# A change to a kernel

A Trainium2 kernel in Tile. Each change is traced through the code before it is run; then its result is given, and at the end why.

## The inputs

From the reference program:

~~~python
D_MODEL = 1024
BATCH = 1
SEQ = 1024
DEPTH = 2
N_MIXERS = 2
N_A = (DEPTH + 1) // 2
N_B = DEPTH // 2
N_META = 16
EXPAND = 2
E_CONV = EXPAND * D_MODEL
CONV_WIDTH = 3
E_MLSTM = EXPAND * D_MODEL
N_HEADS = 4
DV = E_MLSTM // N_HEADS
DK = DV // 2
QK = N_HEADS * DK
CHUNK = 64
RMS_EPS = 1e-6
kernel_name = "hybrid_shortconv_mlstm_interleaved"
_drawn_inputs = setup_inputs
def setup_inputs(seed: int = 0) -> dict:
    key = jax.random.key(seed)
    ks = jax.random.split(key, 12)
    f32 = jnp.float32
    x = jax.random.normal(ks[0], (BATCH, SEQ, D_MODEL), f32)
    meta_tokens = jax.random.normal(ks[1], (N_META, D_MODEL), f32)
    norm_w = 1.0 + 0.05 * jax.random.normal(ks[2], (DEPTH, D_MODEL), f32)
    conv_in_w = jax.random.normal(ks[3], (N_A, D_MODEL, 4 * E_CONV), f32) * D_MODEL ** -0.5
    conv_w = jax.random.normal(ks[4], (N_A, CONV_WIDTH, E_CONV), f32) * CONV_WIDTH ** -0.5
    conv_out_w = jax.random.normal(ks[5], (N_A, E_CONV, D_MODEL), f32) * E_CONV ** -0.5
    n_in = 2 * QK + 3 * E_MLSTM + 2 * N_HEADS
    mlstm_in_w = jax.random.normal(ks[6], (N_B, D_MODEL, n_in), f32) * D_MODEL ** -0.5
    i_bias = 0.1 * jax.random.normal(ks[7], (N_B, N_HEADS), f32)
    f_bias = jnp.linspace(3.0, 6.0, N_HEADS, dtype=f32)[None, :] + 0.1 * jax.random.normal(ks[8], (N_B, N_HEADS), f32)
    mlstm_gate_b = jnp.concatenate([i_bias, f_bias], axis=-1)
    mlstm_head_norm_w = 1.0 + 0.05 * jax.random.normal(ks[9], (N_B, E_MLSTM), f32)
    mlstm_out_w = jax.random.normal(ks[10], (N_B, E_MLSTM, D_MODEL), f32) * E_MLSTM ** -0.5
    final_norm_w = 1.0 + 0.05 * jax.random.normal(ks[11], (D_MODEL,), f32)
    return {"x": x, "meta_tokens": meta_tokens, "norm_w": norm_w, "conv_in_w": conv_in_w,
            "conv_w": conv_w, "conv_out_w": conv_out_w, "mlstm_in_w": mlstm_in_w,
            "mlstm_gate_b": mlstm_gate_b, "mlstm_head_norm_w": mlstm_head_norm_w,
            "mlstm_out_w": mlstm_out_w, "final_norm_w": final_norm_w}
def setup_inputs(seed=0):
    import zlib
    import numpy as np
    out = dict(_drawn_inputs(seed))
    spreads = {}
    factors = {'mlstm_head_norm_w': 4.128}
    for name, (base, spread) in spreads.items():
        noise = np.random.default_rng([zlib.crc32(name.encode()), seed]).standard_normal(out[name].shape)
        drawn = base * np.exp(spread * noise) if base else spread * noise
        out[name] = __import__('jax').numpy.asarray(drawn.astype(out[name].dtype))
    for name, factor in factors.items():
        out[name] = (out[name] * factor).astype(out[name].dtype)
    return out
~~~

## The kernel

This version passes the check below. Parts that the changes do not touch are left out, as marked.

~~~python
from contextlib import ExitStack
from copy import copy
from functools import partial
import concourse.bass as bass
import concourse.tile as tile
from concourse import bass_isa, mybir
from concourse._compat import with_exitstack
F32 = mybir.dt.float32
F16 = mybir.dt.float16
I32 = mybir.dt.int32
AF = mybir.ActivationFunctionType
ALU = mybir.AluOpType
AX = mybir.AxisListType
PSUM = bass.MemoryType.PSUM
# ... lines 15 to 42 left out
def trunk(ctx, tc, hx, wci, wco, wqk, wv, woz, wg, wmo, cw, nw, gb, hnw, fnw, out):
# ... lines 44 to 46 left out
    wraw = ctx.enter_context(tc.tile_pool(name="wraw", bufs=3))
# ... lines 48 to 51 left out
    spreading = {}
    class Largest:
        def __init__(self, mx, name, k=1):
# ... lines 55 to 59 left out
            for i in range(k):
                if "psum" in spreading:
                    t = spreading["psum"](f"all_{name}_{i}")[:, :P]
                    nc.tensor.matmul(t, mx[:, i : i + 1].broadcast_to([P, P]), ident, start=True, stop=True)
                else:
                    row = bounce.tile([1, P], F32, tag="row", name=f"row_{name}_{i}")
                    nc.sync.dma_start(row.rearrange("o (p n) -> (o p) n", n=1), mx[:, i : i + 1])
                    t = spreading["pool"].tile([P, P], F32, tag="all", name=f"all_{name}_{i}")
# ... lines 68 to 93 left out
    def split(dst, raw, s, eng=None, only=("hi", "lo")):
# ... lines 95 to 109 left out
        def put(self, raw, names, tag, only=("hi", "lo")):
# ... lines 111 to 120 left out
                r = self.raws[i] if self.raws else wraw.tile([P, 2, 512], F32, tag="raw", name=f"r{i}_{self.name}")
# ... lines 122 to 188 left out
            raw = wraw.tile([P, 2, 512], F32, tag="raw", name=f"raw_{self.name}")[:, 0, :]
# ... lines 190 to 321 left out
    with tc.tile_pool(name="rise", bufs=1, space=PSUM) as p:
# ... lines 323 to 333 left out
    spreading["pool"] = l0.enter_context(tc.tile_pool(name="largest", bufs=3, side="right", reuse_waits="tile"))
# ... lines 335 to 349 left out
        def __init__(self, tmp, acc, n, blocks, name, sums=None):
# ... lines 351 to 368 left out
                row = self.r[:n, b : b + 1].broadcast_to([n, P])
                ends = [b * n] + [x for x in (512,) if b * n < x < (b + 1) * n] + [(b + 1) * n]
                for lo, hi in zip(ends, ends[1:]):
                    mm(self.acc[:, lo:hi], row, ident[:n, lo - b * n : hi - b * n], lo // 512 not in self.banks, hi in (512, run.stop * n))
                    self.banks.add(lo // 512)
            return self.acc[:, run.start * n : run.stop * n]
        def beside(self, acc):
            other = copy(self)
            other.acc, other.banks = acc, set()
            return other
        def back(self, rs=None):
            at = self.spread()
            rs = self.tmp.tile([P, self.n * self.blocks], F32, name=f"rs_{self.name}") if rs is None else rs
            nc.scalar.copy(rs, at)
            return rs
    class Normed:
        def __init__(self, pool, i, cols, name, spare=None):
            self.i, self.cols = i, cols
            n = cols[0].stop - cols[0].start
            self.rooms = tiles = [pool.tile([P, 2, 2, 2, n], F32, name=f"u32_{name}_{r}") for r in range(2)]
            self.quarters = [[t[:, kh, :, nh, :] for kh in range(2) for nh in range(2)] for t in tiles]
            self.spare = spare or [pool.tile([P, 2, n], F32, name=f"spare_{name}_{r}") for r in range(2)]
        def tiles(self, x, gs):
            for r in gs:
                for k in range(2):
                    kt = 4 * (x // 2) + 2 * r + k
                    yield self.quarters[r][x][:, k], h[:, kt, self.cols[x % 2]], nws[self.i][:, kt : kt + 1]
        def gain(self, x, gs=(0, 1)):
            for q, hv, w in self.tiles(x, gs):
                nc.scalar.activation(q, hv, AF.Identity, scale=w)
        def scale(self, x, rs, gs=(0, 1), eng=None):
            for q, hv, w in self.tiles(x, gs):
                if eng:
                    eng.tensor_tensor(out=q, in0=q, in1=rs, op=ALU.mult)
                else:
                    nc.vector.scalar_tensor_tensor(out=q, in0=hv, scalar=w, in1=rs, op0=ALU.mult, op1=ALU.mult)
    class Squares:
        def __init__(self, pool, w, name):
            self.pool, self.w, self.name = pool, w, name
            self.room = pool.tile([P, 2, 2, w], F32, name=f"ssq_{name}")
            self.sums, self.terms = [None, None], [[], []]
            self.quarters, self.squares = [], []
        def square(self):
            nh, hv = self.quarters.pop(0)
            if self.sums[nh] is not None:
                sq = self.pool.tile([P, 2, self.w], F32, tag="sq", name=f"sq_{self.name}", bufs=3)
                self.squares.append((nh, sq))
            else:
                self.sums[nh] = sq = self.room[:, nh]
                self.terms[nh].append(sq)
            nc.scalar.activation(sq, hv, AF.Square)
        def add(self, eng):
            nh, sq = self.squares.pop(0)
            o = self.sums[nh]
            eng.tensor_tensor(out=o, in0=o, in1=sq, op=ALU.add)
        def total(self, rstd, nh):
            blocks = rstd.blocks // 2
            terms = self.terms[nh] + [sq for n, sq in self.squares if n == nh]
            self.terms[nh], self.squares = [], [x for x in self.squares if x[0] != nh]
            return [partial(rstd.add, t[:, m, b * rstd.n : (b + 1) * rstd.n], (nh * blocks + b,), False) for t in terms for m in range(2) for b in range(blocks)]
    def pool(stack, name, **kw):
        return stack.enter_context(tc.tile_pool(name=name, reuse_waits="tile", **{"bufs": 1, **kw}))
    cw_sb = const.tile([P, NJ, 3], F32, name="cw_sb")
    nc.sync.dma_start(cw_sb, cw)
    gb_sb = const.tile([64, 1], F32, name="gb_sb")
    nc.sync.dma_start(gb_sb, gb)
    hnw_sb = const.tile([P, NJ], F32, name="hnw_sb")
    nc.sync.dma_start(hnw_sb, hnw)
    fnw_sb = const.tile([P, KT], F32, name="fnw_sb")
    nc.sync.dma_start(fnw_sb, fnw)
    ps0, ahead = ExitStack(), ExitStack()
    with l0:
        psum = pool(ps0, "ps0", bufs=4, space=PSUM)
        cpp = pool(l0, "cp0", bufs=4, side="right")
        t0 = ExitStack()
        ub_b = pool(t0, "ub0b")
        QW = TH // 2
        def v2(t):
            return t.rearrange("p (c n) -> p c n", c=2)
        def acc_tile(name):
            return psum.tile([P, 2, 512], F32, tag="acc", name=name)
        def flat(t):
            return t.rearrange("p c n -> p (c n)")
        def spans(acc):
            return [(acc[:, c, :QW], slice(c * QW, (c + 1) * QW)) for c in range(2)]
        def used(acc):
            return acc[:, :, :QW]
        uo0 = [[tuple(p.tile([P, 2, TH], F16, name=f"u0_{r}_{x}_{i}") for x in ("hi", "lo")) for i in range(len(OPS))] for r, p in enumerate((kept_pool, ub_b))]
        cols = [slice(0, TH), slice(TH, TOK)]
        row = pool(t0, "row0")
        cx = row.tile([P, 2 + TOK], F32, name="cx")
        nc.vector.memset(cx[:, 0:2], 0.0)
        cxr = cx[:, 2:].rearrange("p (a n) -> p a n", a=2)
        def row_tile(tag, name):
            return row.tile([P, 2, TH], F32, tag=tag, name=name)
        def copy_out(acc, ds, tag, name):
            t = cpp.tile([P, 528], F32, tag="cp", name=f"{tag}_{name}")[:, :TH]
            nc.scalar.activation(v2(t), used(acc), AF.Identity, scale=ds)
            return t
        with ExitStack() as n0:
            nt = pool(n0, "nt0")
            b12 = tuple(nt.tile([P, 4, TH], F16, name=f"b12_{x}") for x in ("hi", "lo"))
            u32 = Normed(nt, 0, cols, "a")
            u = Operands(
                [
                    (q, {"B12": pair(b12, slice(None), slice(2 * r, 2 * r + 2)), **dict(zip(OPS, uo0[r]))})
                    for r, q in enumerate(u32.quarters)
                ],
                u32.spare,
            )
            rstds = [Rstd(nt, flat(acc_tile(f"psn{nh}")), TH // 5, 5, f"a{nh}") for nh in range(2)]
            held = [u32.quarters[kt % 2][kt // 4 * 2 + 1][:, kt // 2 % 2] for kt in range(KT)]
            def squares(nh, kts):
                for kt in kts:
                    nc.scalar.activation(held[kt], h[:, kt, cols[nh]], AF.Square)
            def plus(a, b, eng=None):
                (eng or nc.vector).tensor_tensor(out=held[b], in0=held[a], in1=held[b], op=ALU.add)
            def total(nh, kts):
                for kt in kts:
                    rstds[nh].add(held[kt], range(5), kt == KT - 1)
            def product(name, *terms):
                acc = acc_tile(f"{name}_xc0")
                for n, (a, b) in enumerate(terms):
                    feed(
                        spans(acc), lambda kt: pair(unit.ops[a], slice(None), slice(kt * P, (kt + 1) * P)),
                        lambda kt, c: pair(u.dst[kt // 2][b], slice(None), kt % 2, c), 4, n == 0,
                    )
                return acc
            with by_hand(mybir.EngineType.PE):
                for kt in range(0, KT, 2):
                    squares(0, (kt, kt + 1))
                    plus(kt, kt + 1)
                    if kt == 2:
                        plus(1, 3)
                    if kt > 0:
                        total(0, (kt + 1,))
                step()
                for kt in range(KT):
                    nc.sync.dma_start(h[:, kt, TH:], hx[:, kt, TH:])
                rstds[0].root()
                squares(1, range(4))
                step()
                plus(0, 1, nc.gpsimd)
                rs0 = rstds[0].back()
                u32.scale(0, rs0, (0,))
                squares(1, (4, 5))
                step()
                plus(2, 3, nc.gpsimd)
                total(1, (1, 3))
                plus(4, 5, nc.gpsimd)
                u32.gain(2, (1,))
                squares(1, (6, 7))
                u32.scale(0, rs0, (1,))
                plus(6, 7)
                u32.scale(2, rs0, (1,), nc.gpsimd)
                total(1, (5, 7))
                step()
                u.hi("P1", 0)
                rstds[1].root()
                u.lo("P1", 0)
                u.hi("P2", 2, (1,))
                rs1 = rstds[1].back()
            with by_hand():
                u.lo("P2", 2, (1,), nc.gpsimd)
                u32.scale(2, rs0, (0,))
                u.hi("P2", 2, (0,))
                u.lo("P2", 2, (0,))
                step()
                unit = take("xc0")
                xt = row_tile("xz", "x_0")
                c11 = product("c11", ("P1", "P1"), ("P2", "P2"))
                c21 = product("c21", ("A21", "P1"), ("P4", "P2"))
                u32.gain(3)
                u32.scale(3, rs1, eng=nc.gpsimd)
                u32.scale(1, rs1)
                u.hi("B12", 1)
                u.lo("B12", 1)
                u.hi("P3", 3)
                u.lo("P3", 3)
                c22 = product("c22", ("A21", "B12"), ("P4", "P3"))
                c12 = product("c12", ("P1", "B12"), ("P2", "P3"))
                nc.scalar.activation(v2(xt[:, 0]), used(c11), AF.Identity, scale=unit.ds)
                step()
                u.t1()
                nc.vector.scalar_tensor_tensor(out=v2(cxr[:, 0]), in0=used(c21), scalar=unit.ds, in1=v2(xt[:, 0]), op0=ALU.mult, op1=ALU.mult)
                u.t2()
                u.t3(nc.gpsimd)
                step()
                u.hi("P6", 4)
                u.lo("P6", 4)
                step()
                u.hi("P5", 0)
                u.lo("P5", 0)
                c2 = copy_out(c22, unit.ds, "c2", "xc0")
                nc.scalar.activation(v2(xt[:, 1]), used(c12), AF.Identity, scale=unit.ds)
                nc.gpsimd.tensor_tensor(out=cxr[:, 1], in0=c2, in1=xt[:, 1], op=ALU.mult)
                u.t4(nc.gpsimd)
                u.hi("P7", 1)
                u.lo("P7", 1)
                step()
                step()
                u.hi("P4", 2)
                u.lo("P4", 2)
        tmp = pool(t0, "tmp0")
        gt = tuple(tmp.tile([P, 7, 2, TH], F16, name=f"g_{x}") for x in ("hi", "lo"))
        def project(name, on11, on12, on21, on22):
            unit = take(name)
            ops = unit.ops
            ds = unit.ds
            step()
            step()
            def run(x, acc, fresh):
                i = OPS.index(x)
                feed(spans(acc), lambda kt: pair(ops[x], slice(None), slice(kt * P, (kt + 1) * P)), lambda kt, c: pair(uo0[kt // 2][i], slice(None), kt % 2, c), 4, fresh)
            x = acc_tile(f"x_{name}")
            w = acc_tile(f"w_{name}")
            run("P1", x, True)
            p1 = copy_out(x, ds, "p1", name)
            run("P2", w, True)
            on11(w, ds, p1)
            step()
            run("P6", x, False)
            u2 = copy_out(x, ds, "u2", name)
            run("P5", w, True)
            p5 = copy_out(w, ds, "p5", name)
            step()
            run("P7", x, False)
            u3 = copy_out(x, ds, "u3", name)
            nc.gpsimd.tensor_tensor(out=u3, in0=u3, in1=p5, op=ALU.add)
            on22(u3)
            run("P3", w, False)
            on12(w, ds, u2)
            step()
            run("P4", x, False)
            on21(x, ds)
        def axpy(dst, acc, ds, addend):
            nc.vector.scalar_tensor_tensor(out=v2(dst), in0=used(acc), scalar=ds, in1=v2(addend), op0=ALU.mult, op1=ALU.add)
        def conv_tile(j, g, between):
            if j > 0:
                xt = row_tile("xz", f"x_{j}")
                c2 = []
                project(
                    f"xc{j}",
                    lambda acc, ds, p: axpy(xt[:, 0], acc, ds, p),
                    lambda acc, ds, p: (
                        axpy(xt[:, 1], acc, ds, p),
                        nc.gpsimd.tensor_tensor(out=cxr[:, 1], in0=c2[0], in1=xt[:, 1], op=ALU.mult),
                    ),
                    lambda acc, ds: nc.vector.scalar_tensor_tensor(out=v2(cxr[:, 0]), in0=used(acc), scalar=ds, in1=v2(xt[:, 0]), op0=ALU.mult, op1=ALU.mult),
                    lambda t: c2.append(t),
                )
            between()
            if j == NJ - 1:
                for un in range(2):
                    units[f"co3_{un}"].largest()
            yh = row_tile("y", f"y_{j}")
            y = yh.rearrange("p a n -> p (a n)")
            nc.scalar.activation(y, cx[:, 2:], AF.Identity, scale=cw_sb[:, j, 2:3])
            for k in (1, 2):
                nc.vector.scalar_tensor_tensor(out=y, in0=cx[:, 2 - k : 2 - k + TOK], scalar=cw_sb[:, j, 2 - k : 3 - k], in1=y, op0=ALU.mult, op1=ALU.add)
            zt = row_tile("xz", f"z_{j}")
            b2 = []
            def gate(i, acc, ds, p):
                axpy(zt[:, i], acc, ds, p)
                nc.scalar.activation(zt[:, i], zt[:, i], AF.Silu)
                nc.gpsimd.tensor_tensor(out=yh[:, i], in0=yh[:, i], in1=zt[:, i], op=ALU.mult)
                if i == 1:
                    nc.gpsimd.tensor_tensor(out=g[:, 1], in0=b2[0], in1=yh[:, 1], op=ALU.mult)
            project(
                f"zb{j}",
                lambda acc, ds, p: gate(0, acc, ds, p),
                lambda acc, ds, p: gate(1, acc, ds, p),
                lambda acc, ds: nc.vector.scalar_tensor_tensor(out=v2(g[:, 0]), in0=used(acc), scalar=ds, in1=v2(yh[:, 0]), op0=ALU.mult, op1=ALU.mult),
                lambda t: b2.append(t),
            )
        class Lane:
            def __init__(self, ops, new, pieces, quarter):
                self.ops, self.new, self.pieces, self.quarter = ops, new, pieces, quarter
        def add_product(name, groups, inv_g, copies, hook=None, direct_in=None, order=None):
            by_products = isinstance(inv_g, dict)
            taken = {}
            for un, gi in order or [(un, gi) for un in range(2) for gi in range(len(groups))]:
                lanes = groups[gi]
                if un not in taken:
                    unit = units.pop(f"{name}_{un}") if by_products else take(f"{name}_{un}")
                    taken[un] = unit.ops, None if by_products else times(unit.inv, inv_g, f"ds_{name}_{un}")
# ... lines 655 to 691 left out
                run("P1", lanes, x, True)
                via_copy(lanes, x, 0, 0, "p1")
                done("P1")
                run("P2", lanes, w, True)
                direct(lanes, w, 0, 0)
                done("P2", (0, 0))
                run("P6", lanes, x, False)
                via_copy(lanes, x, 0, 1, "u2")
                done("P6")
                if len(lanes) == 1 and not order:
                    w = tiles("v")
                run("P5", lanes, w, True)
                direct(lanes, w, 1, 1)
                done("P5")
                run("P7", lanes, x, False)
                via_copy(lanes, x, 1, 1, "u3")
                done("P7", (1, 1))
                run("P3", lanes, w, False)
                direct(lanes, w, 0, 1)
                done("P3", (0, 1))
                run("P4", lanes, x, False)
                direct(lanes, x, 1, 0)
                done("P4", (1, 0))
        def whole_lane(ops, m):
            return Lane(
                ops, lambda name: used(acc_tile(name)),
                lambda acc: [[(acc[:, c], m, slice(c * QW, (c + 1) * QW), True) for c in range(2)]],
                lambda un, mh, nh: v2(h[:, mh * 4 + un * 2 + m, cols[nh]]),
            )
        def part_lane(ops, split):
            n = split[0].stop - split[0].start
            return Lane(
                ops, lambda name: acc_tile(name)[:, :, :n],
                lambda acc: [[(acc[:, m], m, slice(None), True)] for m in range(2)],
                lambda un, mh, nh: h[:, mh * 4 + un * 2 : mh * 4 + un * 2 + 2, split[nh]],
            )
        def copy_two(acc, ds, name):
            n = acc.shape[2]
            t = cpp.tile([P, 528], F32, tag="cp", name=name)[:, : 2 * n].rearrange("p (a n) -> p a n", a=2)
            nc.scalar.activation(t, acc, AF.Identity, scale=ds)
            return t
        def ops_in(t):
            return {x: pair(t, slice(None), i) for i, x in enumerate(OPS)}
        part_ops = [{x: pair(uo0[0][i], slice(None), slice(None), c) for i, x in enumerate(OPS)} for c in (slice(0, 264), slice(264, 520))]
        def conv_out(G, inv_g):
            add_product(f"co{G}", [[whole_lane(ops_in(gt), m) for m in range(2)]], inv_g, copy_two)
        def group_ops(G, g32, mxg):
            s, inv = block_scale(mxg, WT, f"g{G}")
            if G == 3:
                flat = g32.rearrange("p e a n -> p e (a n)")
                for cs, ops in zip(SPLIT0, part_ops):
                    moving_ops([([flat[:, 2 * kh : 2 * kh + 2, c] for kh in range(2) for c in cs], ops)], s, nc.gpsimd)
            else:
                moving_ops([([g32[:, 2 * kh : 2 * kh + 2, i, :] for kh in range(2) for i in range(2)], ops_in(gt))], s)
            return inv
        pending = None
        invs = {}
        def between():
            if pending is not None:
                invs[pending[0]] = group_ops(*pending)
        for j in range(NJ):
            jj = j % 4
            if jj == 0:
                g_new = tmp.tile([P, 4, 2, TH], F32, tag="g32", name=f"g32_{j}")
                m_new = small.tile([P, 4], F32, tag="mxg", name=f"mxg_{j}", bufs=2)
            if j == NJ - 1:
                early = pool(ahead, "ahead", side="right")
                for un in range(2):
                    unit = units[f"co3_{un}"]
                    unit.raws = [early.tile([P, 2, 512], F32, name=f"early_{un}_{i}") for i in range(2)]
                    unit.load()
            conv_tile(j, g_new[:, jj], between)
            absmax(m_new[:, jj : jj + 1], g_new[:, jj].rearrange("p a n -> p (a n)"))
            if pending is not None:
                G = pending[0]
                pending = None
                if G < 2:
                    conv_out(G, invs[G])
            if jj == 3:
                pending = (j // 4, g_new, m_new)
        between()
        conv_out(2, invs[2])
        t0.close()
        l1 = ExitStack()
        ctx.push(l1)
        ub = pool(l1, "ub1")
        uo = tuple(ub.tile([P, 7, 4, HALF], F16, name=f"u1_{x}") for x in ("hi", "lo"))
        um = ub.tile([P, KT, 48], F16, name="um")
        nc.gpsimd.memset(um, 0.0)
        u_ops = {x: pair(uo, slice(None), i) for i, x in enumerate(OPS)}
        meta = slice(0, NMETA)
        halves = [slice(NMETA, NMETA + HALF), slice(NMETA + HALF, TOK)]
        free = [t for ops in uo0[0] for t in ops]
        def kept_tile(dtype=F16, n=TOK):
            t = free.pop().rearrange("p a n -> p (a n)")
            return (t.bitcast(F32) if dtype == F32 else t)[:, :n]
        kt_ = tuple([kept_tile() for _ in range(2)] for _ in range(2))
        qt = tuple([kept_tile(n=SEQ) for _ in range(2)] for _ in range(2))
        qd = {c: kept_tile(F32, 2 * CHUNK).rearrange("p (a n) -> p a n", a=2) for c in range(1, NC)}
        spots = [kept_tile(F32, TOK // 2) for _ in range(3)]
        w_tiles = [t[:, :HALF] for t in spots]
        def kept_at(which, mh, nh):
            t, off = {"k": (kt_, NMETA), "q": (qt, 0)}[which]
            return tuple(x[mh][:, off + nh * HALF : off + (nh + 1) * HALF] for x in t)
        qkv = const.tile([P, 1], F32, name="qkv")
        nc.vector.memset(qkv, QKV_SCALE)
        def keep(dst, t, eng=None):
            nc.scalar.copy(dst[0], t)
            (eng or nc.gpsimd).tensor_tensor(out=dst[1], in0=t, in1=dst[0], op=ALU.subtract)
        def keep_acc(dst, acc):
            nc.scalar.activation(dst[0], acc, AF.Copy, scale=QKV_SCALE)
            nc.vector.scalar_tensor_tensor(out=dst[1], in0=acc, scalar=QKV_SCALE, in1=dst[0], op0=ALU.mult, op1=ALU.subtract)
        def plain(ops, mh, kt, sl=slice(0, P)):
            x = (("P1", "P2"), ("A21", "P4"))[mh][kt // 4]
            o = (kt % 4) * P
            return pair(ops[x], slice(None), slice(o + sl.start, o + sl.stop))
        def meta_products(ops, pm, opened=False):
            for mh in range(2):
                for kt in range(KT):
                    w = plain(ops, mh, kt)
                    first, last = mh == 0 and kt == 0, mh == 1 and kt == KT - 1
                    mm(pm[:, mh * 48 : (mh + 1) * 48], w[0], um[:, kt, :], first and not opened, False)
                    mm(pm[:, mh * 48 : mh * 48 + NMETA], w[1], um[:, kt, 0:NMETA], False, last)
        def meta_keys(pm, name):
            pm = pm.rearrange("p (m n) -> p m n", m=2)
            k32 = small.tile([P, 2, NMETA], F32, tag="k32", name=name, bufs=2)
            nc.scalar.activation(k32, pm[:, :, 32:48], AF.Identity, scale=qkv)
            nc.vector.scalar_tensor_tensor(out=k32, in0=pm[:, :, 0:NMETA], scalar=qkv, in1=k32, op0=ALU.mult, op1=ALU.add)
            for mh in range(2):
                keep(tuple(x[mh][:, :NMETA] for x in kt_), k32[:, mh])
        dram = l1.enter_context(tc.tile_pool(name="dram1", bufs=1, space=DRAM))
        e_d = dram.tile([NH, TOK], F32, name="e_d")
        m_d = dram.tile([NH, TOK], F32, name="m_d")
        i_d = dram.tile([NH, TOK], F32, name="i_d")
        blocks = [(NMETA + b * P, P) for b in range(8)] + [(0, NMETA)]
        acol, wcol, decay = (
            spots[2][:, start : start + a * n].rearrange("p (a n) -> p a n", a=a)
            for start, a, n in ((CHUNK + P, 9, NH), (CHUNK + P + 9 * NH, 9, NH), (CHUNK + P + 18 * NH, NH, NC - 2))
        )
        def decays(hd, room):
            dec = room[:, : SEQ - CHUNK].rearrange("p (c n) -> p c n", c=NC - 1)
            nc.sync.dma_start(room[:, : SEQ - CHUNK], i_d[hd : hd + 1, NMETA + CHUNK :].partition_broadcast(P))
            return dec
        def room(x):
            t = uo[0][:, OPS.index(x)]
            return t[:, 0:2], t[:, 2:4]
        units["co3_1"].rooms = {"a": room("P7"), "b": room("P4"), "c": room("P3"), "d": room("P6")}
        ds3 = {}
        for un in range(2):
            unit = units[f"co3_{un}"]
            if un == 0:
                ready("co3_0")
            else:
                unit.scales()
                for i in range(4):
                    unit.sum(i)
                unit.operands("a")
                unit.operands("d")
            ds = times(unit.inv, invs[3], f"ds_co3_{un}")
            for part in range(2):
                ds3[un, part] = ds
        ahead.close()
        g_unit = take("g")
        dsg = times(g_unit.inv, inv_u[1], "dsg")
        nt = pool(l0, "nt1", side="right")
        sqs = [Squares(nt, 264 - 8 * part, f"b{part}") for part in range(2)]
# ... lines 858 to 867 left out
        rstds, rs, at = [None, None], [None, None], [None, None]
# ... lines 869 to 872 left out
        def totals(part, nh, then=None, behind=0):
            if rstds[part] is None:
                rstds[part] = Rstd(nt, flat(acc_tile(f"psm{part}")), (88, 128)[part], (6, 4)[part], f"b{part}")
# ... lines 876 to 932 left out
        with by_hand(mybir.EngineType.PE):
# ... lines 934 to 937 left out
            acc = {x: acc_tile(f"{x}0") for x in "qk"}
            pg = acc_tile("pg")
# ... lines 940 to 1024 left out
            v_unit.largest()
            rows = [t.rearrange("p a b c n -> p (a b c n)") for t in u32.rooms]
            left = [t[:, 3 * TOK :] for t in rows]
            rows = [t[:, i * TOK : (i + 1) * TOK] for t in rows for i in range(3)]
            gate, real = sqs[0].room.rearrange("p a b n -> p (a b n)")[: 32 + NH, :TOK], slice(NMETA, TOK)
            m, e_row, logf, b, i_row = (rows[i][:NH] for i in (0, 1, 3, 4, 5))
            ga = rows[3][32 : 32 + NH]
            zero, ne = rs[1][:NH, : CHUNK + NMETA], left[0][:NH, :NC]
            for cols, src in ((real, pg.rearrange("p c n -> p (c n)")), (meta, pgm)):
                nc.scalar.activation(gate[:, cols], src[: 32 + NH], AF.Identity, scale=dsg[: 32 + NH], bias=gb_sb[: 32 + NH])
                nc.vector.scalar_tensor_tensor(out=gate[:, cols], in0=src[64 : 96 + NH], scalar=dsg[: 32 + NH], in1=gate[:, cols], op0=ALU.mult, op1=ALU.add)
            logi, gf = gate[:NH], gate[32 : 32 + NH]
            u.hi("P4", 2)
            u.lo("P4", 2, eng=pool_)
            nc.scalar.activation(ga, gf, AF.Abs)
            run("q", "P3", 1)
            km = rstds[1].acc[:, 512 + 128 : 512 + 128 + 96]
            meta_products(k_unit.ops, km, True)
            nc.scalar.activation(ga, ga, AF.Exp, scale=-1.0)
            table(AF.Ln)
            nc.vector.memset(zero, 0.0)
            v_unit.scales()
            v_unit.sum(0)
            v_unit.sum(1)
            run("k", "P6", 0)
            copy_acc("k", 0, of["k", 0, 1])
            nc.scalar.activation(ga, ga, AF.Ln, bias=1.0)
            table(AF.Exp)
            axpy("k", 1, of["k", 0, 1])
            nc.vector.scalar_tensor_tensor(out=logf, in0=gf, scalar=0.0, in1=ga, op0=ALU.min, op1=ALU.subtract)
            nc.vector.tensor_tensor_scan(out=m, data0=logf, data1=logi, initial=0.0, op0=ALU.add, op1=ALU.max)
            nc.sync.dma_start(m_d, m)
            run("q", "P6", 0)
            copy_acc("q", 0, of["q", 0, 1])
            axpy("q", 1, of["q", 0, 1])
            seg = [slice(0 if c == 0 else NMETA + c * CHUNK, NMETA + (c + 1) * CHUNK) for c in range(NC)]
            for s in seg:
                nc.vector.tensor_tensor_scan(out=b[:, s], data0=logf[:, s], data1=zero[:, : s.stop - s.start], initial=0.0, op0=ALU.add, op1=ALU.add)
            kept("k", 0, 1)
            v_unit.operands("a", "hi")
            run("k", "P7", 0)
            axpy("k", 0, of["k", 1, 1])
            nc.vector.tensor_tensor(out=e_row, in0=m, in1=b, op=ALU.subtract)
            nc.sync.dma_start(e_d, e_row)
            a_row, w_row = logi, gate[32 : 32 + NH]
            for c, s in enumerate(seg[: NC - 1]):
                nc.vector.tensor_scalar(out=ne[:, c : c + 1], in0=e_row[:, s.stop - 1 : s.stop], scalar1=-1.0, scalar2=None, op0=ALU.mult)
            nc.vector.tensor_tensor(out=a_row, in0=logi, in1=b, op=ALU.subtract)
            for s in seg[1:]:
                nc.scalar.activation(i_row[:, s], e_row[:, s], AF.Exp, scale=-1.0, bias=m[:, s.start - 1 : s.start])
            nc.sync.dma_start(i_d[:, seg[1].start :], i_row[:, seg[1].start :])
            dec = decays(0, left[1])
            run("q", "P7", 0)
            for c, s in enumerate(seg[: NC - 1]):
                nc.scalar.activation(w_row[:, s], a_row[:, s], AF.Exp, bias=ne[:, c : c + 1])
            axpy("q", 0, of["q", 1, 1])
            v_unit.operands("a", "lo")
            run("k", "P4", 0)
            keep_acc(kept_at("k", 1, 0), acc["k"][:, 0])
            kept("q", 0, 1)
            kept("k", 1, 1)
            for c in range(1, NC - 1):
                nc.sync.dma_start(decay[:, :, c - 1], i_d[:, seg[c].stop - 1].partition_broadcast(P))
            run("q", "P4", 0)
            nc.scalar.activation(qd[1][:, 1], acc["q"][:, 0, CHUNK:], AF.Copy, scale=QKV_SCALE)
            keep_acc(kept_at("q", 1, 0), acc["q"][:, 0])
            kept("q", 1, 1)
            pa = pg[:, 0].rearrange("p (b h) -> p b h", h=64)
            for i, (s0, sn) in enumerate(blocks[:8]):
                nc.tensor.transpose(pa[:sn, i, : 32 + NH], gate[:, s0 : s0 + sn], ident[: 32 + NH, : 32 + NH])
            pam = pg[:, 1, : 32 + NH]
            nc.tensor.transpose(pam[:NMETA], gate[:, meta], ident[: 32 + NH, : 32 + NH])
            for t, x in ((acol, slice(0, NH)), (wcol, slice(32, 32 + NH))):
                nc.vector.tensor_copy(t[:, :8, :], pa[:, :, x])
                nc.vector.tensor_copy(t[:NMETA, 8, :], pam[:NMETA, x])
            for c in range(1, NC):
                nc.gpsimd.tensor_tensor(out=qd[c], in0=qd[c], in1=dec[:, c - 1 : c].broadcast_to([P, 2, CHUNK]), op=ALU.mult)
            meta_keys(km, "k32_0")
            v_unit.sum(2)
            v_unit.sum(3)
            for step_ in "bcd":
                v_unit.operands(step_)
        ps0.close()
        psum = pool(l1, "ps1", bufs=4, space=PSUM)
    one = pool(l1, "one1")
    def acc_tile(name):
        return psum.tile([P, 512], F32, tag="acc", name=name)
    def s_tile(name):
        return psum.tile([P, 512], F32, tag="s", name=name)
    spreading["psum"] = s_tile
    tmp = pool(l1, "tmp1")
    def w_tile(name):
        return tmp.tile([P, HALF], F32, tag="w", name=name, bufs=4)
    def project(name, sc, on11, on12, on21, on22, fresh_tile=w_tile, tokens_out=False, extra=None, during=None):
        unit = take(name)
        ops, s = unit.ops, unit.s
        ds = sc(unit)
        step()
        step()
        def run(x, acc, fresh):
            if not tokens_out:
                feed([(acc, slice(None))], lambda kt: pair(ops[x], slice(None), slice(kt * P, (kt + 1) * P)), lambda kt, c: pair(u_ops[x], slice(None), kt, c), 4, fresh)
                return
            for kt in range(4):
                for q, (a, b) in enumerate(PASSES):
                    for t in range(4):
                        mm(
                            acc[:, t * P : (t + 1) * P], u_ops[x][b][:, kt, t * P : (t + 1) * P], ops[x][a][:, kt * P : (kt + 1) * P],
                            fresh and kt == 0 and q == 0 and t == 0, kt == 3 and q == 2,
                        )
        def copy_out(acc, tag):
            t = fresh_tile(f"{tag}_{name}")
            nc.scalar.activation(t, acc, AF.Identity, scale=ds)
            return t
        x = acc_tile(f"x_{name}")
        w = acc_tile(f"w_{name}")
        def axpy(acc, t):
            nc.vector.scalar_tensor_tensor(out=t, in0=acc, scalar=ds, in1=t, op0=ALU.mult, op1=ALU.add)
            return t
        run("P1", x, True)
        p1 = copy_out(x, "p1")
        run("P2", w, True)
        on11(axpy(w, p1))
        step()
        if during:
            during()
        run("P6", x, False)
        u2 = copy_out(x, "u2")
        run("P5", w, True)
        p5 = copy_out(w, "p5")
        step()
        run("P7", x, False)
        u3 = copy_out(x, "u3")
        nc.gpsimd.tensor_tensor(out=u3, in0=u3, in1=p5, op=ALU.add)
        on22(u3)
        run("P3", w, False)
        on12(axpy(w, u2))
        step()
        run("P4", x, False)
        on21(x, ds)
        if extra:
            extra(ops)
        return s
    n32 = [tmp.tile([P, 4, HALF], F32, name=f"n32_{i}") for i in range(2)]
    NR = 64 + NMETA
    v_m, kw_m, p_m = (spots[0].bitcast(F16)[:NR, i : i + n] for i, n in ((0, DV), (DV, 256), (DV + 256, CHUNK)))
    one_m = one.tile([NR, 1], F16, name="one_m")
    for t in (v_m, kw_m, p_m):
        nc.gpsimd.memset(t, 0.0)
    nc.vector.memset(one_m, 1.0)
    nc.vector.memset(one_m[32:64], 0.0)
    ones16 = one.tile([P, 1], F16, name="ones16")
    nc.vector.memset(ones16, 1.0)
    def q_or_k(hd, which, ip=None):
        if which == 0:
            dec = decays(hd, ip.tile([P, SEQ - CHUNK], F32, name=f"dec{hd}"))
        def at(mh, nh):
            return kept_at("qk"[which], mh, nh)
        def kept(mh, nh):
            def f(v):
                keep(at(mh, nh), v)
                if which == 0:
                    for c, run in ((1, slice(CHUNK, HALF)),) if nh == 0 else ((2, slice(0, CHUNK)), (3, slice(CHUNK, HALF))):
                        nc.gpsimd.tensor_tensor(out=qd[c][:, mh], in0=v[:, run], in1=dec[:, c - 1], op=ALU.mult)
            return f
        def kept_acc(acc, ds):
# ... lines 1191 to 1277 left out
    class Attention:
# ... lines 1279 to 1343 left out
        def state(self, v, c):
            hd, at = self.hd, self.at
            ps = [acc_tile(f"st{hd}_{c}_{i}") for i in range(2)]
# ... lines 1347 to 1382 left out
        def own(self, v, c):
            num = [acc_tile(f"num{self.hd}_{c}_{i}").rearrange("p (a n) -> p a n", a=2) for i in range(2)]
# ... lines 1385 to 1484 left out
        nc.scalar.activation(t, acc, AF.Identity, scale=ds)
        return t
    def whole_lane(ops, m):
        return Lane(
            ops, acc_tile, lambda acc: [[(acc, m, slice(None), True)]],
            lambda un, mh, nh: h[:, mh * 4 + un * 2 + m, halves[nh]],
        )
    def part_lane(ops, split):
        return Lane(
            ops, lambda name: acc_tile(name).rearrange("p (a n) -> p a n", a=2),
# ... lines 1495 to 1497 left out
    def last_products(gates, zp, gp):
# ... lines 1499 to 1570 left out
        with by_hand(mybir.EngineType.PE):
            following = units[f"mo{hd}_1"]
            following.load()
            x, w = acc_tile("x_z_last"), acc_tile("w_z_last")
# ... lines 1575 to 1591 left out
            v = acc_tile("v_z_last")
# ... lines 1593 to 1793 left out
~~~

## The check

Each version is built for the chip and then run in the instruction-level simulator with its race detector on. The run must end, and the outputs must be finite and agree with the reference within bounds. A version can fail by a data race, a semaphore race, a deadlock, NaN or inf, wrong values, a read of memory that it has not written, or a refusal by the build. The simulator fills memory that was never written with NaN and refuses most reads of bytes that still belong to an earlier tile. Tile gives a tile its slot at its first write; tiles of one tag take their slots in the order in which the code first writes them, while other ready work may be reordered; a deadlock over slots is found when the kernel is built.

## Change 1, to the kernel above

~~~diff
--- before.py
+++ after.py
@@ -449,6 +449,7 @@
             return psum.tile([P, 2, 512], F32, tag="acc", name=name)
         def flat(t):
             return t.rearrange("p c n -> p (c n)")
+        spreading["psum"] = lambda name: acc_tile(name)[:, 0]
         def spans(acc):
             return [(acc[:, c, :QW], slice(c * QW, (c + 1) * QW)) for c in range(2)]
         def used(acc):
@@ -1105,6 +1106,7 @@
             for step_ in "bcd":
                 v_unit.operands(step_)
         ps0.close()
+        del spreading["psum"]
         psum = pool(l1, "ps1", bufs=4, space=PSUM)
     one = pool(l1, "one1")
     def acc_tile(name):
~~~

### Trace

1. Hunk by hunk.
   - Hunk 1 sets `spreading["psum"]` to a function returning `acc_tile(name)[:, 0]`. This touches pool `ps0`, tag `acc`, four buffers, and the branch taken in `Largest`.
   - Hunk 2 deletes that key after `ps0.close()`, before `ps1` opens.

2. New path in `Largest`. For each `i` the code now runs `t = spreading["psum"](...)[:, :P]` and `nc.tensor.matmul(t, mx[:, i : i + 1].broadcast_to([P, P]), ident, start=True, stop=True)`. The old path was a DMA to `bounce`, then a `[P, P]` SBUF tile in pool `largest` with its own three slots. `acc_tile(name)[:, 0]` is `[P, 512]`, so the cut is `[P, 128]` fp32, 512 bytes in one bank. The operands are SBUF tiles and the result is PSUM, which TensorE may write. With `ident` as the moving operand, each output row holds the 128 partition values of `mx`, so the spread itself is correct.

3. Does the start flag harm another group? The Trainium skill's PSUM page says a first matmul clears written-bits across the whole 2 KiB bank in the quadrants it writes. The new tile owns both of its banks while it lives, so no open sum loses its bits. That closes if a slot can be had.

4. Slot count. `acc_tile` is `[P, 2, 512]` fp32: 4096 bytes, two banks. Four buffers take 16 KiB, all eight banks of a partition. The new tile takes two banks to use 512 bytes, and there is no fifth slot.

5. First trips. In `project` of layer 0 the tiles it makes itself are `x` and `w`, so at most two slots remain for a spread. The `c11`, `c21`, `c22`, `c12` sequence uses four, but the copy of `c11` into `xt` is placed before the following `step()`, so a slot can come free. In `conv_out` two lanes with `x` and `w` fill four slots; a later spread there can wait until a lane's last read. The body of `step()` is left out, so no fault is claimed in these places.

6. Last trip: the block under `by_hand(mybir.EngineType.PE)`. It makes `acc = {x: acc_tile(f"{x}0") for x in "qk"}` and `pg = acc_tile("pg")`, and `v_unit.largest()` comes later. Which `acc` tiles still have readers or writers after that call?
   - `pg`: read by `pg.rearrange("p c n -> p (c n)")` into 1024 gate columns, then written by the transposes into `pg[:, 0]` and `pg[:, 1]`.
   - `acc["q"]`: `run("q", "P3", 1)`, P6, P7 and P4 follow, then `keep_acc(kept_at("q", 1, 0), acc["q"][:, 0])`.
   - `acc["k"]`: `run("k", "P6", 0)`, P7 and P4 follow, then its `keep_acc`.
   - `rstds[1].acc`: `km = rstds[1].acc[:, 512 + 128 : 512 + 128 + 96]` is written by `meta_products` and read by `meta_keys` near the end.

7. Could `km` sit inside one of the other three, leaving a slot free? `totals` prints `Rstd(nt, flat(acc_tile(f"psm{part}")), ...)`, a tile of its own, though lines 876 to 932 are left out. `pg` uses all 1024 columns, and bank 1 of `q` and `k` carries live sums (`run("q", "P3", 1)`, and `axpy("k", 1, ...)` after `km` is filled). `km` occupies columns 640 to 735, in bank 1, so it cannot overlay them. Four distinct live tiles fill four slots.

8. Can the new matmul wait its turn? Its first write needs one of those tiles released, and a release depends on all accessors.
   - `k` is freed after `run("k", "P4", 0)`.
   - `q` is freed after `run("q", "P4", 0)`.
   - `pg` is freed after the transposes are copied out.
   - `km` is filled by `meta_products`, after `run("q", "P3", 1)`.

   All of these include PE instructions written after `v_unit.largest()`, and `by_hand` names PE, so PE keeps the written order. The spread matmul stands ahead of `run("q", "P3", 1)` and waits for a slot that only later PE work can free: a cycle. The body of `largest()` is left out, but its name and the later `v_unit.scales()` place the `Largest` there. Under the old DMA path this spread took an SBUF slot, so the cycle is new.

9. Hunk 2. `project` of layer 1 needs `s_tile`, which `spreading["psum"] = s_tile` restores. Nothing printed between deletion and assignment builds a `Largest`. That place holds.

10. Weighing. Values, flags and shapes on the new path are sound. The slot cycle is met while the kernel is built, on every schedule that respects PE's written order. The forecast is a deadlock over the four `acc` slots at `v_unit.largest()`. The remaining doubt is the unprinted body of `largest()`.

Verdict before the run: it deadlocks (chance of passing: 7 in 100).

### Result

The version deadlocked.

~~~text
DeadlockException: Deadlock detected!
Tile r1_v0_1_10660 (needed by I-10661, InstDMACopy from kernel.py::122) is waiting for a slot of tag 'raw' of pool 'wraw' (bufs=3); all of that tag's slots are held by r0_v0_0_10345, r0_v0_1_10658, r1_v0_0_10347.
Tile all_v0_0_0_10366 (needed by I-10367, InstMatmult from kernel.py::63) is waiting for a slot of tag 'acc' of pool 'ps0' (bufs=4); all of that tag's slots are held by k0_10122, pg_10123, psm1_10095, q0_10121.
If the tiles on a line above must be live at the same time, raise bufs= for their tag or give some of them another tag.
  line 1791, in kernel: with tile.TileContext(nc, schedule_with_timeline_sim=True) as tc:
~~~

## Trying a fix

Step 8 found this cycle: `all_v0_0_0_10366` awaits one of four `acc` slots held by `k0_10122`, `pg_10123`, `psm1_10095`, `q0_10121`; `wraw` likely stalls behind it. The DMA spread must return once `pg` fills the pool, covering any spread in the left-out lines before `v_unit.largest()`.

~~~diff
--- before.py
+++ after.py
@@ -939,4 +939,5 @@
             acc = {x: acc_tile(f"{x}0") for x in "qk"}
             pg = acc_tile("pg")
+            del spreading["psum"]
             def gate_terms(o, terms, first, last):
                 w = g_unit.w
@@ -1107,5 +1108,4 @@
                 v_unit.operands(step_)
         ps0.close()
-        del spreading["psum"]
         psum = pool(l1, "ps1", bufs=4, space=PSUM)
     one = pool(l1, "one1")
~~~

After `pg` is named, `Largest` takes the `bounce` and `largest` pools again, as in the passing kernel, so the v0 spread needs no `acc` slot and the `wraw` wait should end with it. Earlier layer 0 spreads stay in PSUM. Those had no line in the message, but a spread or wrong value hidden by the build failure could still show. `s_tile` restores the key for layer 1, and pool `largest` outlives `ps0`. A pass is likely. Chance of passing: 84 in 100.

The patched version passed the check.

The run confirms that no `acc` slot is short once spreads after `pg` is named leave PSUM; it was in the simulator, not on a chip. The patch cures the fault, giving up the PSUM spread from there to the end of layer 0, `v0` included. "Once `pg` fills the pool" is loose: a slot is taken at first write. The `del` placement allows for left-out lines, a guess no run tested alone.

## Why change 1 failed

The pool gives each tag a fixed number of slots, here `bufs=4`, and by the check section a tile takes one at its first write. A first write that must precede the work which frees its slot cannot be placed. Before the change the spread used pools `bounce` and `largest`, so it asked `ps0` for nothing. That PE keeps written order under `by_hand` is likely but not shown, since its body is left out.

On a chip. The build stops while the instructions are being ordered, so no program exists and nothing reaches a chip.

The trace in hindsight. The forecast was right. Steps 6 to 8 decided it: four live tiles in four slots, and a matmul queued ahead of the work that frees them. Step 8 rested on the unprinted bodies of `largest()` and `by_hand`; the failing run settles that a spread matmul for `v0_0` asks for a slot while all four are held. Step 5 left the early spreads open because `step()` is unseen. Tiles of one tag are first written in code order, so spreads written before the four holders already had their slots, and the patched version passes with spreads ahead of the deletion still in PSUM. The trace did not foresee the second waiting tag, `raw`.

To carry over. When a change moves a helper's scratch tile into a shared PSUM tag, count the live tiles of that tag at every call of the helper while the switch is on, and check whether the work that frees a slot is ordered behind the helper's own matmul.
